# A change to a kernel

A Trainium2 kernel in raw Bass. Each change is traced through the code before it is run; then its result is given, and at the end why.

## The inputs

From the reference program:

~~~python
D_MODEL = 1024
BATCH = 1
SEQ = 1024
DEPTH = 2
HEAD_DIM = 64
GRID_W = 64
RMS_EPS = 1e-6
NEG = -1e30
A_HEADS = 8
B_HEADS = 8
DILATED_BRANCHES = ((128, 1), (512, 4), (2048, 16))
WIN_BLOCK = 128
NA_ROWS = 8
NA_COLS = 16
C_HEADS = 16
Q_LORA = 384
KV_LORA = 128
QK_NOPE = 64
QK_ROPE = 32
V_DIM = 64
ROPE_THETA = 10000.0
Q_BLOCK = 128
T5_BUCKETS = 32
T5_MAX_DIST = 1024
T5_HEADS = max(A_HEADS, C_HEADS)
D_FF = -(-8 * D_MODEL // (3 * 256)) * 256
N_EVEN = (DEPTH + 1) // 2
N_ODD = DEPTH // 2
kernel_name = "hybrid_dilated_natten_mla_encoder"
_drawn_inputs = setup_inputs
def setup_inputs(seed: int = 0) -> dict:
    key = jax.random.key(seed)
    ks = jax.random.split(key, 20)
    f32 = jnp.float32
    def w(k, shape, fan_in):
        return jax.random.normal(k, shape, f32) * (fan_in ** -0.5)
    def gain(k, shape):
        return 1.0 + 0.01 * jax.random.normal(k, shape, f32)
    mix_a_b = (A_HEADS + B_HEADS) * HEAD_DIM
    return {
        "x": jax.random.normal(ks[0], (BATCH, SEQ, D_MODEL), f32),
        "t5_table": 0.1 * jax.random.normal(ks[1], (T5_BUCKETS, T5_HEADS), f32),
        "attn_norm": gain(ks[2], (DEPTH, D_MODEL)),
        "ffn_norm": gain(ks[3], (DEPTH, D_MODEL)),
        "even_w_in": w(ks[4], (N_EVEN, D_MODEL, 3 * mix_a_b), D_MODEL),
        "na_rpb": 0.1 * jax.random.normal(ks[5], (N_EVEN, B_HEADS, 2 * NA_ROWS - 1, 2 * NA_COLS - 1), f32),
        "even_w_out": w(ks[6], (N_EVEN, mix_a_b, D_MODEL), mix_a_b),
        "odd_w_in": w(ks[7], (N_ODD, D_MODEL, Q_LORA + KV_LORA + QK_ROPE), D_MODEL),
        "mla_q_norm": gain(ks[8], (N_ODD, Q_LORA)),
        "mla_w_uq": w(ks[9], (N_ODD, Q_LORA, C_HEADS * (QK_NOPE + QK_ROPE)), Q_LORA),
        "mla_kv_norm": gain(ks[10], (N_ODD, KV_LORA)),
        "mla_w_uk": w(ks[11], (N_ODD, KV_LORA, C_HEADS * QK_NOPE), KV_LORA),
        "mla_w_uv": w(ks[12], (N_ODD, KV_LORA, C_HEADS * V_DIM), KV_LORA),
        "odd_w_out": w(ks[13], (N_ODD, C_HEADS * V_DIM, D_MODEL), C_HEADS * V_DIM),
        "ffn_w_gate": w(ks[14], (DEPTH, D_MODEL, D_FF), D_MODEL),
        "ffn_w_up": w(ks[15], (DEPTH, D_MODEL, D_FF), D_MODEL),
        "ffn_w_down": w(ks[16], (DEPTH, D_FF, D_MODEL), D_FF),
        "final_norm": gain(ks[17], (D_MODEL,)),
    }
def setup_inputs(seed=0):
    import zlib
    import numpy as np
    out = dict(_drawn_inputs(seed))
    spreads = {}
    factors = {'t5_table': 4.676,
     'attn_norm': 8.0,
     'ffn_norm': 5.646,
     'na_rpb': 4.706,
     'mla_q_norm': 8.0,
     'mla_kv_norm': 8.0,
     'final_norm': 5.748}
    for name, (base, spread) in spreads.items():
        noise = np.random.default_rng([zlib.crc32(name.encode()), seed]).standard_normal(out[name].shape)
        drawn = base * np.exp(spread * noise) if base else spread * noise
        out[name] = __import__('jax').numpy.asarray(drawn.astype(out[name].dtype))
    for name, factor in factors.items():
        out[name] = (out[name] * factor).astype(out[name].dtype)
    return out
~~~

## The kernel

This version passes the check below. Parts that the changes do not touch are left out, as marked.

~~~python
from contextlib import ExitStack
import concourse.bass as bass
from concourse import mybir
F32 = mybir.dt.float32
F32R = mybir.dt.float32r
ALU = mybir.AluOpType
ACT = mybir.ActivationFunctionType
P = 128
SEQ = 1024
DM = 1024
KT = DM // P
HALF = SEQ // 2
QB = SEQ // P
HD = 64
# ... lines 15 to 18 left out
QT, KVT, ROPE = 3, 1, 32
UQ = HD + ROPE
C_SCALE = float(UQ) ** -0.5
# ... lines 22 to 28 left out
NSTEP = 2 * QB
PAIRS = 8
TILES = PAIRS * NSTEP
# ... lines 32 to 60 left out
PHASES = [
# ... lines 62 to 70 left out
    ("attn_c", {"st0": 8 * PAIRS, "whi": 2 * PAIRS, "ws": 2 * PAIRS, "sw": QT * PAIRS}),
# ... lines 72 to 86 left out
def at(phase, sem, n, it=0, per=0):
    unit = 16 if sem in DMAS else 1
    v = (BASE[phase].get(sem, 0) + n) * unit
    return v if per == 0 else it * (per * unit) + v
def filler_even(t):
    pair, x = (t - 5) // NSTEP + 1, (t - 5) % NSTEP
# ... lines 93 to 104 stand in the diff
    return ap.rearrange("p (b c) -> p b c", c=P)
def build(nc, x, t5, gains, w_even, rpb, w_even_out, w_odd, w_uq, w_uk, w_uv, w_odd_out, w_gate, w_up,
          w_down, eye, flip, onehot, cos, sin, mask_b, out):
    ctx = ExitStack()
    with ctx:
        def sb(name, shape, dt):
            return ctx.enter_context(nc.sbuf_tensor(name, shape, dt))
        xT = sb("xT", [P, KT * SEQ], F32)
        stage = sb("stage", [P, 2, KT * P], F32)
        row = sb("row", [P, SEQ], F32)
        rstd = sb("rstd", [P, SEQ], F32)
        hT = sb("hT", [P, 2, KT, SEQ], F32R)
        W = sb("W", [P, 2, 2, KT * P], F32R)
        kq = sb("kq", [P, 9, SEQ], F32R)
        vv = sb("vv", [P, QB, 2, P], F32R)
        pt = sb("pt", [P, 6 * SEQ], F32R)
        eye_t = sb("eye_t", [P, P], F32)
        flip_t = sb("flip_t", [P, P], F32)
        ones = sb("ones", [P, P], F32)
        gain = sb("gain", [P, 44], F32)
        eps = sb("eps", [P, 1], F32)
# ... lines 126 to 131 stand in the diff
        PT = pt[:, :].rearrange("p (s k u q) -> p s k u q", s=2, k=QB, u=3)
        act = pt[:, 0:4 * SEQ].rearrange("p (f s t) -> p f s t", f=2, s=2)
        cos_t = stage[:, 1, :]
# ... lines 135 to 142 left out
        park = nc.dram_tensor("park", (P, KT * SEQ), F32, kind="Internal").ap()
        heads = nc.dram_tensor("heads", (DM, SEQ), F32, kind="Internal").ap()
        rel_a = nc.dram_tensor("rel_a", (8, REL), F32, kind="Internal").ap()
        rel_c = nc.dram_tensor("rel_c", (16, REL), F32, kind="Internal").ap()
# ... lines 147 to 153 stand in the diff
        xin = [stage[:, 0, :], stage[:, 1, :], row[:, :], rstd[:, :]]
        def plain(eng):
            eng.sem_inc(S["passed"], 1)
# ... lines 157 to 160 left out
        def even_ops(h):
            return [kq[:, 3 * (h % 3) + j, :] for j in range(3)]
        def latent_ops(h):
            if h % 3 == 0:
# ... lines 165 to 170 stand in the diff
            return a_window(t % QB)
        def even_bank(pair, n):
            return (psS[n // 2][:, n % 2 * HALF:(n % 2 + 1) * HALF] if n < 4 else psD[7 - n]) if pair == 0 else ps_p
        def c_bank(pair, n):
            if pair > 0:
                return ps_p
            return (psS[0][:, 0:HALF], psS[0][:, HALF:SEQ], psS[1][:, 0:HALF], psS[1][:, HALF:SEQ],
                    psT[0], psT[1], psD[3], psD[2])[n]
        block = ctx.enter_context(nc.Block())
        @block.sync
        def _(sp):
# ... lines 182 to 212 left out
            def rel_table(rel, t0, h, head):
                if h >= 2:
                    sp.wait_ge(S["biased"], t0 + QB * (h - 1))
# ... lines 216 to 225 left out
            def store_head(t0, g):
                pair, e, c = g // 8, g // 4 % 2, g % 4 * 256
                sp.wait_ge(S["o_sum"], t0 // 2 + g + 1)
                sp.dma_start(heads[pair * P + e * HD:pair * P + (e + 1) * HD, c:c + 256], o_out[:, g % 2, :])\
                    .then_inc(S[f"od{g % 2}"], 16)
            def early_heads(ph, t0, tiles):
                for b in range(2):
                    sp.wait_ge(S[f"od{b}"], 16 * (t0 // 4 + 4 * (tiles[-1] + 1)))
# ... lines 234 to 239 stand in the diff
            sp.wait_ge(S["pk"], at("load", "pk", 1))
            sp.wait_ge(S["nl"], at("norm_a0", "nl", 16))
# ... lines 242 to 253 stand in the diff
                        even_weights(n)
                if step == 9 and pair < 3:
                    rel_table(rel_a, 0, 2 * pair + 2, 2 * pair + 2)
# ... lines 257 to 262 left out
                if t == (PAIRS - 1) * NSTEP + 6:
                    sp.wait_ge(S["prod"], 6 * PAIRS)
                    early_heads("proj_0", 0, EARLY["proj_0"])
            def proj_weights(ph, w):
                sp.wait_ge(S["ws"], at(ph, "ws", 0))
                if ph == "proj_1":
                    sp.wait_ge(S["r_rot"], 6 * PAIRS)
# ... lines 270 to 289 left out
            load("latent", 4, w_odd[:, 4 * P:4 * P + ROPE].rearrange("(k p) c -> p k c", p=P))
# ... lines 291 to 295 left out
            uq = w_uq.rearrange("(k p) (h c) -> k p h c", p=P, c=UQ)
            def latent_weights(pair):
                sp.wait_ge(S["ws"], at("attn_c", "ws", 2 * pair))
                for k in range(QT):
                    sp.dma_start(stage[:, 0, k * P:(k + 1) * P].rearrange("p (h c) -> p h c", h=2),
                                 uq[k, :, 2 * pair:2 * pair + 2, 0:HD]).then_inc(S["st0"], 16)
                    o = (QT + k) * P
                    sp.dma_start(stage[:, 0, o:o + 2 * ROPE].rearrange("p (h c) -> p h c", h=2),
                                 uq[k, :, 2 * pair:2 * pair + 2, HD:UQ]).then_inc(S["st0"], 16)
                o = 2 * QT * P
# ... lines 306 to 320 stand in the diff
                    rel_table(rel_c, TILES, 2 * pair + 2, 2 * pair + 2)
                if step == 1 and 1 <= pair < PAIRS:
                    rel_table(rel_c, TILES, 2 * pair + 1, 2 * pair + 1)
                if t == (PAIRS - 1) * NSTEP + 6:
                    sp.wait_ge(S["prod"], 14 * PAIRS)
                    sp.wait_ge(S["scored"], TILES + 15 * QB)
# ... lines 327 to 329 left out
            for t in range(QB):
# ... lines 331 to 335 left out
        def _(pool):
# ... lines 337 to 342 left out
            def split(ph, n, w, free, it=0, per=0, cols=KT * P, dmas=1, buf=None, swap=None):
# ... lines 344 to 353 left out
                src, hi, lo = stage[:, b, 0:cols], wslot(w, 0)[:, 0:cols], wslot(w, 1)[:, 0:cols]
                plain(pool)
                pool.tensor_copy(hi, src).then_inc(S["whi"], 1)
                pool.wait_ge(S["whi"], at(ph, "whi", n + 1, it, per))
                pool.tensor_tensor(lo, src, hi.bitcast(F32), ALU.subtract).then_inc(S["ws"], 1)
# ... lines 359 to 364 left out
            def even_split(n, half):
                if half == 0:
                    pool.wait_ge(S[f"st{n % 2}"], at("even", f"st{n % 2}", n // 2 + 1))
                    if n >= 2:
                        pool.wait_ge(S["prod"], 2 * (n - 1))
                half_split("even", n, half, n % 2, n % 2, None)
            def latent_split(pair, half):
                if half == 0:
# ... lines 373 to 377 left out
                    if pair >= 2:
                        pool.wait_ge(S["prod"], 6 * PAIRS + 8 * (pair - 1))
                half_split("attn_c", pair, half, pair % 2, 0, None)
            def normalise(t0, t, window):
                s = score(t)[:, 0:window(t)[1]]
                pool.wait_ge(S["recip"], t0 + t + 1)
                pool.tensor_scalar(s, s, rden[:, t % 4:t % 4 + 1], 1.0, ALU.mult, ALU.mult).then_inc(S["normed"], 1)
            def split_heads(ph, n):
                j = BACK[ph][0][n]
                pool.wait_ge(S["ol0"], at(ph, "ol0", len(EARLY[ph])))
                hi, lo = hT[:, 0, j, :], hT[:, 1, j, :]
                pool.tensor_copy(hi, lo.bitcast(F32)).then_inc(S["eh"], 1)
                pool.wait_ge(S["eh"], at(ph, "eh", n + 1))
                pool.tensor_tensor(lo, lo.bitcast(F32), hi.bitcast(F32), ALU.subtract).then_inc(S["el"], 1)
# ... lines 392 to 426 left out
            for n in range(5):
                split("latent", n, n % 3, ("sc", n - 2, 0) if n >= 3 else None,
                      cols=KT * P if n < 4 else KT * ROPE)
# ... lines 430 to 445 left out
        def _(pe):
            def product(ps, h, ks, wop, rhs, norm=None):
                o = ps[:, h * HALF:(h + 1) * HALF]
                for n, k in enumerate(ks):
                    if norm in BACK:
                        if k in BACK[norm][1]:
                            pe.wait_ge(S["nl"], at(norm, "nl", BACK[norm][1].index(k) + 1))
# ... lines 453 to 499 left out
            def scores(t0, t, window, operands):
                k0, nk, _ = window(t)
# ... lines 502 to 510 left out
                mm.then_inc(S["scored"], 1)
# ... lines 512 to 522 left out
            def values(t0, g, window):
                k0, nk, _ = window(2 * g)
# ... lines 525 to 532 left out
                for j in range(nk // P):
                    for s in range(2):
                        mm = pe.matmul(blocks(ps_o[:, 0:256]), vv[:, k0 // P + j, g // 4 % 2, :],
# ... lines 536 to 538 left out
            def turn_v(t0, pair, h):
                n = t0 // 8 + 2 * pair + h
                pe.wait_ge(S["v_row"], n + 1)
                if h:
                    pe.wait_ge(S["v_lo"], n)
                elif pair:
                    pe.wait_ge(S["v_row"], n + 2)
                for j in range(4):
                    o = h * HALF + j * P
                    mm = pe.transpose(ps_p[:, j * P:(j + 1) * P], row[:, o:o + P], eye_t[:, :])
                mm.then_inc(S["v_turn"], 1)
            def even_product(pair, n, part):
                c, h = n // 2, n % 2
                if part == 0:
                    pe.wait_ge(S["ws"], at("even", "ws", 2 * (3 * pair + c) + 2))
# ... lines 554 to 563 stand in the diff
                for k in range(4 * part, 4 * part + 4):
                    if pair == 0 and c == 0:
                        pe.wait_ge(S["nl"], at("norm_a0", "nl", KT * h + k + 1))
# ... lines 567 to 569 left out
                if part:
                    mm.then_inc(S["prod"], 1)
            def even_operands(h):
                q, kh, kl = even_ops(h)
                return [(q, kh), (q, kl)]
            for n in range(6):
                even_product(0, n, 0)
                even_product(0, n, 1)
            for t in range(-1, TILES + 3):
                pair, step = t // NSTEP, t % NSTEP
# ... lines 580 to 589 stand in the diff
                if t >= 4 and t % 2 == 0:
                    values(0, (t - 4) // 2, window_even)
                if step in (2, 3) and 0 <= pair < PAIRS:
                    turn_v(0, pair, step - 2)
                if filler_even(t):
                    even_product(*filler_even(t))
# ... lines 596 to 606 left out
            def ffn(ph, norm):
                with pe.Fori(0, NFF, 1) as it:
                    for f in range(2):
                        for h, g in FFN_ORDER:
# ... lines 611 to 613 left out
                            sem = "pr" if g else "sl"
                            pe.wait_ge(S[sem], at(ph, sem, 2 * f + h - 1, it, 4))
# ... lines 616 to 648 left out
            for c in range(2, 5):
                pe.wait_ge(S["ws"], at("latent", "ws", c + 1))
                pe.wait_ge(S["raw"], at("latent", "raw", c - 1))
                for h in range(2):
                    mm = product(psS[c % 2], h, range(KT),
                                 lambda s, k, c=c: whalf(c % 3, s, k, P if c < 4 else ROPE), h_of)
                mm.then_inc(S["sc"], 1)
            mean_square("latent", [QT, KVT])
            def c_product(pair, n):
                kind, h = n // 2, n % 2
                if n == (0 if pair else 2):
                    pe.wait_ge(S["ws"], at("attn_c", "ws", 2 * pair + 2))
# ... lines 661 to 674 stand in the diff
                elif kind == 1:
                    pe.wait_ge(S["nl"], at("latent", "nl", 2 * QT))
                ks, off = ((3,), 2 * QT * P) if kind == 0 else ((3,), 2 * QT * P + P) if kind == 3 else \
                    (range(QT), QT * P if kind == 1 else 0)
                o = c_bank(pair, n)
                for i, k in enumerate(ks):
                    j = 0 if kind in (0, 3) else k
                    hi, lo = whalf(pair % 2, 0, j, off=off), whalf(pair % 2, 1, j, off=off)
                    pe.matmul(o, hi, h_of(0, k, h), start=i == 0, stop=False)
                    pe.matmul(o, hi, h_of(1, k, h), start=False, stop=False)
                    mm = pe.matmul(o, lo, h_of(0, k, h), start=False, stop=i == len(ks) - 1)
                mm.then_inc(S["prod"], 1)
            def c_operands(h):
                qh, ql, kh, kl = [x[0:UQ, :] for x in latent_ops(h)]
                return [(qh, kh), (qh, kl), (ql, kh)]
            for n in (2, 3, 0, 1, 4, 5, 6, 7):
                c_product(0, n)
            for t in range(-1, TILES + 3):
                pair, step = t // NSTEP, t % NSTEP
# ... lines 694 to 705 stand in the diff
                if t >= 4 and t % 2 == 0:
                    values(TILES, (t - 4) // 2, window_c)
                if step in (2, 3) and 0 <= pair < PAIRS:
                    turn_v(TILES, pair, step - 2)
                if filler_c(t):
                    c_product(*filler_c(t))
# ... lines 712 to 717 left out
            for t in range(QB):
# ... lines 719 to 727 left out
        def _(sc):
# ... lines 729 to 732 left out
            def root(ph, n, u, h, width):
                sc.wait_ge(S["sqm"], at(ph, "sqm", u))
                sc.activation(rstd[:, h * HALF:(h + 1) * HALF], psD[h][:, :], ACT.Sqrt,
                              bias=eps[:, 0:1], scale=1.0 / width).then_inc(S["sr"], 1)
# ... lines 737 to 740 left out
            def norm(ph, keep=True, park_x=False):
                if ph in AHEAD:
                    for j in range(KT):
# ... lines 744 to 746 left out
                        to = rstd[:, 0:HALF] if j == 0 else row[:, (j % 2) * HALF:(j % 2 + 1) * HALF]
                        sc.activation(to, x3[:, j, 0:HALF], ACT.Square).then_inc(S["sq"], 1)
# ... lines 749 to 772 left out
            def keep_p_hi(t0, t, window):
                nt = window(t)[1] // P
                cut = (nt + 1) // 2
                if t >= 3:
                    sc.wait_ge(S["pv"], t0 // 2 + (t - 3) // 2 + 1)
                for b, (j0, j1) in enumerate(((0, cut), (cut, nt))):
                    sc.wait_ge(S["turned"], 2 * (t0 + t) + b + 1)
                    sc.activation(PT[:, 0, j0:j1, t % 3, :], blocks(psT[b][:, 0:(j1 - j0) * P]), ACT.Copy)\
                        .then_inc(S["p_hi"], 1)
            def keep_o_lo(t0, g):
# ... lines 783 to 785 left out
                sc.activation(o_lo[:, :], ps_o[HD:P, 0:256], ACT.Copy).then_inc(S["o_lo"], 1)
            def keep_v_row(t0, pair, h, bank):
# ... lines 788 to 790 left out
                sc.activation(row[:, h * HALF:(h + 1) * HALF], bank, ACT.Copy).then_inc(S["v_row"], 1)
            def keep_v_hi(t0, pair, h):
# ... lines 793 to 796 left out
                sc.activation(vv[:, 4 * h:4 * h + 4, :, 0:HD],
                              ps_p[:, :].rearrange("p (k e d) -> p k e d", k=4, e=2), ACT.Copy).then_inc(S["v_hi"], 1)
            def even_evict(pair, n):
                c, h = n // 2, n % 2
# ... lines 801 to 819 stand in the diff
                pair, step = t // NSTEP, t % NSTEP
                if t and filler_even(t - 1) and filler_even(t - 1)[2]:
# ... lines 822 to 831 stand in the diff
                late = LATE[ph]
                for b in range(2):
# ... lines 834 to 842 left out
                for j in BACK[ph][1]:
                    if j not in late:
                        sc.wait_ge(S["ol0"], at(ph, "ol0", len(EARLY[ph])))
                    elif j == late[0]:
                        sc.wait_ge(S["ol1"], at(ph, "ol1", len(late)))
                    sc.activation(hT[:, 0, j, :], hT[:, 1, j, :].bitcast(F32), ACT.Copy).then_inc(S["nh"], 1)
            def ffn(ph):
                with sc.Fori(0, NFF, 1) as it:
                    for f in range(2):
                        for h in range(2):
                            c = slice(h * HALF, (h + 1) * HALF)
                            sc.wait_ge(S["sc"], at(ph, "sc", ffn_sc(f, h, 0), it, 8))
                            sc.wait_ge(S["al"], at(ph, "al", 2 * f + h - 1, it, 4))
                            sc.activation(row[:, c], psS[0][:, c], ACT.Silu).then_inc(S["sl"], 1)
                        for h in range(2):
                            c = slice(h * HALF, (h + 1) * HALF)
                            sc.wait_ge(S["pr"], at(ph, "pr", 2 * f + h + 1, it, 4))
                            sc.activation(act[:, f, 0, c], row[:, c], ACT.Copy).then_inc(S["ah"], 1)
# ... lines 861 to 866 left out
            for c in range(5):
                sc.wait_ge(S["sc"], at("latent", "sc", c + 1))
                sc.activation(x3[:, c, :], psS[c % 2][:, :], ACT.Copy).then_inc(S["raw"], 1)
# ... lines 870 to 883 left out
            sc.wait_ge(S["rp"], at("latent", "rp", 4))
            for h in range(3):
# ... lines 886 to 913 stand in the diff
                pair, step = t // NSTEP, t % NSTEP
                if t and filler_c(t - 1):
# ... lines 916 to 925 stand in the diff
            norm("norm_f1")
            ffn("ffn_1")
            norm("last", keep=False)
        @block.vector
        def _(ve):
# ... lines 931 to 939 left out
            for t in range(QB):
                ve.wait_ge(S["xt"], t + 1)
                ve.tensor_copy(x3[:, :, t * P:(t + 1) * P], blocks(psS[t % 2][:, :])).then_inc(S["xc"], 1)
# ... lines 943 to 947 left out
            def scaled(ph, u, h, src, g):
                ve.scalar_tensor_tensor(psD[2 + u % 2][:, :], src[:, h * HALF:(h + 1) * HALF],
                                        gain[:, g:g + 1], rstd[:, h * HALF:(h + 1) * HALF],
                                        ALU.mult, ALU.mult).then_inc(S["nt"], 1)
            def keep_lo(ph, u, j, h):
                c = slice(h * HALF, (h + 1) * HALF)
                ve.wait_ge(S["nh"], at(ph, "nh", u + 1))
                ve.tensor_tensor(hT[:, 1, j, c], psD[2 + u % 2][:, :], hT[:, 0, j, c].bitcast(F32),
                                 ALU.subtract).then_inc(S["nl"], 1)
# ... lines 957 to 971 left out
            def bias_scores(t0, t, window, wide):
                _, nk, off = window(t)
# ... lines 974 to 977 left out
                ve.wait_ge(S["scored"], t0 + t + 1)
# ... lines 979 to 987 left out
            def keep_p_lo(t0, t, window):
                nt = window(t)[1] // P
                cut = (nt + 1) // 2
                for b, (j0, j1) in enumerate(((0, cut), (cut, nt))):
                    ve.wait_ge(S["p_hi"], 2 * (t0 + t) + b + 1)
                    ve.tensor_tensor(PT[:, 1, j0:j1, t % 3, :], blocks(psT[b][:, 0:(j1 - j0) * P]),
                                     PT[:, 0, j0:j1, t % 3, :].bitcast(F32), ALU.subtract).then_inc(S["p_lo"], 1)
            def sum_o(t0, g):
# ... lines 996 to 998 left out
                ve.tensor_tensor(o_out[:, g % 2, :], ps_o[0:HD, 0:256], o_lo[:, :], ALU.add).then_inc(S["o_sum"], 1)
            def keep_v_lo(t0, pair, h):
                ve.wait_ge(S["v_hi"], t0 // 8 + 2 * pair + h + 1)
                v = vv[:, 4 * h:4 * h + 4, :, :]
                ve.tensor_tensor(v[:, :, :, HD:P], ps_p[:, :].rearrange("p (k e d) -> p k e d", k=4, e=2),
# ... lines 1004 to 1023 stand in the diff
                rows = "p (r c) -> p r c"
                off = xT[:, OFF_B:OFF_B + NROW * GRID]
                col = rstd[:, 0:GRID].unsqueeze(1).broadcast_to([P, NROW, GRID])
                ve.tensor_tensor(table(h)[:, 0:NROW * GRID].rearrange(rows, c=GRID),
                                 off.rearrange(rows, c=GRID), col, ALU.add).then_inc(S["b_tab"], 1)
                ve.tensor_tensor(table(h)[:, NROW * GRID:2 * NROW * GRID], off,
                                 rstd[:, GRID:(NROW + 1) * GRID], ALU.add).then_inc(S["b_tab"], 1)
                ve.wait_ge(S["b_tab"], 2 * (h - QB + 1))
            for n in range(4):
                even_evict(0, n)
            for t in range(TILES + 5):
                pair, step = t // NSTEP, t % NSTEP
                if t < TILES:
                    bias_scores(0, t, window_even, t < TILES // 2)
                if t and filler_even(t - 1) and filler_even(t - 1)[2] and filler_even(t - 1)[1] < 4:
                    even_evict(*filler_even(t - 1)[0:2])
                if step in (3, 4) and pair < PAIRS:
                    keep_v_lo(0, pair, step - 3)
                if 2 <= t < TILES + 2:
                    keep_p_lo(0, t - 2, window_even)
# ... lines 1044 to 1051 left out
            def proj(ph):
                for n, j in enumerate(BACK[ph][1]):
                    ve.wait_ge(S["nh"], at(ph, "nh", n + 1))
                    ve.tensor_tensor(hT[:, 1, j, :], hT[:, 1, j, :].bitcast(F32), hT[:, 0, j, :].bitcast(F32),
                                     ALU.subtract).then_inc(S["nl"], 1)
# ... lines 1057 to 1063 left out
            def ffn(ph):
                with ve.Fori(0, NFF, 1) as it:
                    for f in range(2):
                        for h in range(2):
# ... lines 1068 to 1074 left out
                            ve.tensor_tensor(act[:, f, 1, c], row[:, c], act[:, f, 0, c].bitcast(F32),
                                             ALU.subtract).then_inc(S["al"], 1)
# ... lines 1077 to 1089 left out
            def rotate(ph, it, per, src, n, temp):
                plain(ve)
                ve.stream_shuffle(temp[0:n, :], src, swap).then_inc(S["rp"], 1)
                ve.tensor_tensor(psS[0][0:n, :], src, cos_t[0:n, :], ALU.mult).then_inc(S["rp"], 1)
                ve.wait_ge(S["rp"], at(ph, "rp", 2, it, per))
                ve.tensor_tensor(temp[0:n, :], temp[0:n, :], xT[0:n, SIN:SIN + SEQ], ALU.mult)\
# ... lines 1096 to 1100 left out
            rotate("latent", 0, 0, x3[0:ROPE, 4, :], ROPE, x3[0:ROPE, 5, :])
# ... lines 1102 to 1105 left out
            for h in range(3):
                ve.wait_ge(S["kr_hi"], at("latent", "kr_hi", 3))
                kh, kl = latent_ops(h)[2:]
                ve.tensor_tensor(kl[HD:UQ, :], psS[0][0:ROPE, :], kh[HD:UQ, :].bitcast(F32), ALU.subtract)\
                    .then_inc(S["kr_lo"], 1)
            def c_evict(pair, n):
# ... lines 1112 to 1118 stand in the diff
                    ve.scalar_tensor_tensor(rq, rq, C_SCALE, cos_t[0:HD, cols], ALU.mult, ALU.mult)\
# ... lines 1120 to 1142 stand in the diff
                pair, step = t // NSTEP, t % NSTEP
                if t < TILES:
                    bias_scores(TILES, t, window_c, True)
                if t and filler_c(t - 1) and filler_c(t - 1)[1] < 6:
                    c_evict(*filler_c(t - 1))
                if step in (3, 4) and pair < PAIRS:
                    keep_v_lo(TILES, pair, step - 3)
                if 2 <= t < TILES + 2:
                    keep_p_lo(TILES, t - 2, window_c)
# ... lines 1152 to 1159 left out
            for h in range(2):
                reciprocal("last", h, h)
                for j in range(KT):
                    xm = x3[:, j, h * HALF:(h + 1) * HALF]
                    ve.scalar_tensor_tensor(xm, xm, gain[:, 32 + j:33 + j], rstd[:, h * HALF:(h + 1) * HALF],
                                            ALU.mult, ALU.mult).then_inc(S["nt"], 1)
# ... lines 1166 to 1224 left out
~~~

## The check

Each version is built for the chip and then run in the instruction-level simulator with its race detector on. The run must end, and the outputs must be finite and agree with the reference within bounds. A version can fail by a data race, a semaphore race, a deadlock, NaN or inf, wrong values, a read of memory that it has not written, or a refusal by the build. The simulator fills memory that was never written with NaN and refuses most reads of bytes that still belong to an earlier tile.

## Change 1, to the kernel above

~~~diff
--- before.py
+++ after.py
@@ -93,12 +93,17 @@
     if t >= 5 and pair < PAIRS and x < 12:
         return pair, x // 2, x % 2
     return None
-STEPS_C = {0: 0, 1: 1, 2: 2, 4: 3, 5: 4, 6: 5, 8: 6, 9: 7}
+STEPS_C = {0: 0, 1: 1, 3: 2, 5: 3, 7: 4, 8: 6, 9: 5, 10: 7}
 def filler_c(t):
-    pair, x = (t - 7) // NSTEP + 1, (t - 7) % NSTEP
-    if t >= 7 and pair < PAIRS and x in STEPS_C:
+    pair, x = (t - 6) // NSTEP + 1, (t - 6) % NSTEP
+    if t >= 6 and pair < PAIRS and x in STEPS_C:
         return pair, STEPS_C[x]
     return None
+def done_c(pair, n):
+    order = (0, 1, 2, 3, 4, 6, 5, 7) if pair else (2, 3, 0, 1, 4, 5, 6, 7)
+    return 6 * PAIRS + 8 * pair + order.index(n) + 1
+EV0_C, EV1_C = (4, 0, 8, 0, 12, 16), (0, 4, 0, 8, 0, 0)
+EV_EVEN, EV_C = 12 * PAIRS, (16, 8)
 def flipped(ap):
     return ap.rearrange("p (b c) -> p b c", c=P)[:, :, ::-1]
 def blocks(ap):
@@ -126,6 +131,7 @@
         mneg = sb("mneg", [P, 4], F32)
         den = sb("den", [P, 4], F32)
         rden = sb("rden", [P, 4], F32)
+        split_x = sb("split_x", [P, 2, HALF], F32R)
         o_lo = sb("o_lo", [HD, 256], F32)
         o_out = sb("o_out", [HD, 2, 256], F32)
         x3 = xT[:, :].rearrange("p (j t) -> p j t", j=KT)
@@ -147,7 +153,7 @@
         offs = nc.dram_tensor("offs", (8 * 15, PADW), F32, kind="Internal").ap()
         names = sorted({k for _, d in PHASES for k in d}
                        | {"scored", "biased", "exped", "recip", "normed", "turned", "p_hi", "p_lo", "pv", "o_lo", "o_sum",
-                          "od0", "od1", "prod", "k_hi", "k_lo", "q_hi", "q_lo", "r_rot", "r_hi", "r_lo", "v_row",
+                          "od0", "od1", "prod", "ev_hi", "ev_lo", "ev0", "ev1", "r_rot", "v_row",
                           "v_turn", "v_hi", "v_lo", "tb0", "tb1", "offs_in", "mask_in", "b_tab"}
                        | {"const", "setup", "passed", "xl0", "xl1", "xl2", "xl3", "scr", "toh"})
         S = {k: ctx.enter_context(nc.semaphore("s_" + k)) for k in names}
@@ -165,6 +171,9 @@
                 return [kq[:, j, :] for j in range(4)]
             j = 2 + 2 * (h % 3)
             return [hT[:, 0, j, :], hT[:, 1, j, :], hT[:, 0, j + 1, :], hT[:, 1, j + 1, :]]
+        row2 = row[:, :].rearrange("p (s t) -> p s t", s=2).bitcast(F32R)
+        def split_buf(n):
+            return row2 if n in (1, 3) else split_x[:, :, :]
         def window_even(t):
             return a_window(t % QB) if t < TILES // 2 else b_window(t % QB)
         def window_c(t):
@@ -234,6 +243,22 @@
                 for j in tiles:
                     sp.dma_start(hT[:, 1, j, :].bitcast(F32), heads[j * P:(j + 1) * P, :])\
                         .then_inc(S["ol0"], 16)
+            def move_even(pair, n):
+                c, h = n // 2, n % 2
+                cols, b, sem = slice(h * HALF, (h + 1) * HALF), split_buf(n), S[f"ev{n % 2}"]
+                sp.wait_ge(S["ev_lo"], 4 * pair + n + 1)
+                for e in range(2):
+                    q, kh, kl = even_ops(2 * pair + e)
+                    if 2 * pair + e >= 3:
+                        sp.wait_ge(S["scored"], QB * (2 * pair + e - 2))
+                    rows = slice(e * HD, (e + 1) * HD)
+                    if c == 0:
+                        for d in range(2):
+                            sp.dma_start(kh[d * HD:(d + 1) * HD, cols].bitcast(F32), b[rows, 0, :].bitcast(F32)).then_inc(sem, 16)
+                            sp.dma_start(kl[d * HD:(d + 1) * HD, cols].bitcast(F32), b[rows, 1, :].bitcast(F32)).then_inc(sem, 16)
+                    else:
+                        sp.dma_start(q[0:HD, cols].bitcast(F32), b[rows, 0, :].bitcast(F32)).then_inc(sem, 16)
+                        sp.dma_start(q[HD:P, cols].bitcast(F32), b[rows, 1, :].bitcast(F32)).then_inc(sem, 16)
             for n in range(3):
                 even_weights(n)
             sp.wait_ge(S["scr"], 48)
@@ -242,12 +267,16 @@
             rel_table(rel_a, 0, 0, 0)
             rel_table(rel_a, 0, 1, 1)
             sp.dma_start(rstd[:, 0:(NROW + 1) * GRID], mask_b[:, :]).then_inc(S["mask_in"], 16)
+            for n in range(4):
+                move_even(0, n)
             even_weights(3)
             even_weights(4)
             for t in range(TILES + 6):
                 pair, step = t // NSTEP, t % NSTEP
                 if t >= 6 and t % 2 == 0:
                     store_head(0, (t - 6) // 2)
+                if t and filler_even(t - 1) and filler_even(t - 1)[2] and filler_even(t - 1)[1] < 4:
+                    move_even(*filler_even(t - 1)[0:2])
                 if pair < PAIRS - 1 and step in (2, 4, 10):
                     n = 3 * pair + (5 if step == 2 else 6 if step == 4 else 7)
                     if n < 3 * PAIRS:
@@ -306,15 +335,37 @@
                 sp.dma_start(stage[:, 0, o:o + P], w_uk[:, pair * P:(pair + 1) * P]).then_inc(S["st0"], 16)
                 sp.dma_start(stage[:, 0, o + P:o + 2 * P], w_uv[:, pair * P:(pair + 1) * P])\
                     .then_inc(S["st0"], 16)
+            def move_c(pair, n):
+                kind, h = n // 2, n % 2
+                cols, b, sem = slice(h * HALF, (h + 1) * HALF), split_buf(n), S["ev0" if n == 5 else f"ev{n % 2}"]
+                if n == 5:
+                    b = split_x[:, :, :]
+                sp.wait_ge(S["ev_lo"], 4 * PAIRS + 6 * pair + n + 1)
+                for e in range(2):
+                    qh, ql, kh, kl = latent_ops(2 * pair + e)
+                    if 2 * pair + e >= 3:
+                        sp.wait_ge(S["scored"], TILES + QB * (2 * pair + e - 2))
+                    if kind == 0:
+                        rows, to, hi, lo = slice(e * HD, (e + 1) * HD), slice(0, HD), kh, kl
+                    elif kind == 1:
+                        rows, to, hi, lo = slice(e * ROPE, (e + 1) * ROPE), slice(HD, UQ), qh, ql
+                    else:
+                        rows, to, hi, lo = slice(e * HD, (e + 1) * HD), slice(0, HD), qh, ql
+                    sp.dma_start(hi[to, cols].bitcast(F32), b[rows, 0, :].bitcast(F32)).then_inc(sem, 16)
+                    sp.dma_start(lo[to, cols].bitcast(F32), b[rows, 1, :].bitcast(F32)).then_inc(sem, 16)
             latent_weights(0)
             sp.wait_ge(S["kr_lo"], at("latent", "kr_lo", 3))
             rel_table(rel_c, TILES, 0, 0)
             rel_table(rel_c, TILES, 1, 1)
+            for n in range(6):
+                move_c(0, n)
             latent_weights(1)
             for t in range(TILES + 6):
                 pair, step = t // NSTEP, t % NSTEP
                 if t >= 6 and t % 2 == 0:
                     store_head(TILES, (t - 6) // 2)
+                if t and filler_c(t - 1) and filler_c(t - 1)[1] < 6:
+                    move_c(*filler_c(t - 1))
                 if pair < PAIRS - 2 and step == 5:
                     latent_weights(pair + 2)
                 if step == 9 and pair < PAIRS - 1:
@@ -554,10 +605,8 @@
                     if pair:
                         if n == 0:
                             pe.wait_ge(S["v_lo"], 2 * pair)
-                        elif n < 3:
-                            pe.wait_ge(S["k_lo"], 8 * pair + 4 * n)
                         elif n < 5:
-                            pe.wait_ge(S["q_lo"], 4 * pair + 2 * (n - 2))
+                            pe.wait_ge(S["ev_lo"], 4 * pair + n)
                         else:
                             pe.wait_ge(S["v_row"], 2 * pair + 1)
                 o, w = even_bank(pair, n), (3 * pair + c) % 2
@@ -580,10 +629,10 @@
                 if t + 1 < TILES:
                     nxt = (t + 1) // NSTEP
                     if (t + 1) % NSTEP == 0:
-                        pe.wait_ge(S["k_lo"], 8 * nxt + 8)
-                        pe.wait_ge(S["q_lo"], 4 * nxt + 2)
-                    elif (t + 1) % NSTEP == 1:
-                        pe.wait_ge(S["q_lo"], 4 * nxt + 4)
+                        pe.wait_ge(S["ev0"], 16 * 12 * (nxt + 1))
+                        pe.wait_ge(S["ev1"], 16 * (12 * nxt + 8))
+                    elif (t + 1) % NSTEP == 4:
+                        pe.wait_ge(S["ev1"], 16 * 12 * (nxt + 1))
                     scores(0, t + 1, window_even, even_operands)
                 if 2 <= t < TILES + 2:
                     turn_scores(0, t - 2, window_even)
@@ -661,14 +710,14 @@
                 if pair:
                     if n == 0:
                         pe.wait_ge(S["v_lo"], 2 * (PAIRS + pair))
-                    elif n < 3:
-                        pe.wait_ge(S["k_lo"], 8 * PAIRS + 4 * pair + 2 * n)
                     elif n < 5:
-                        pe.wait_ge(S["r_lo"], 4 * pair + 2 * (n - 2))
-                    elif n < 7:
-                        pe.wait_ge(S["q_lo"], 4 * (PAIRS + pair) + 2 * (n - 4))
+                        pe.wait_ge(S["ev_lo"], 4 * PAIRS + 6 * pair + n)
+                    elif n == 6:
+                        pe.wait_ge(S["ev_lo"], 4 * PAIRS + 6 * pair + 5)
+                    elif n == 5:
+                        pe.wait_ge(S["v_row"], 2 * (PAIRS + pair) + 1)
                     else:
-                        pe.wait_ge(S["v_row"], 2 * (PAIRS + pair) + 1)
+                        pe.wait_ge(S["ev_lo"], 4 * PAIRS + 6 * pair + 6)
                 elif kind == 0:
                     pe.wait_ge(S["nl"], at("latent", "nl", 8))
                     pe.wait_ge(S["kr_lo"], at("latent", "kr_lo", 3))
@@ -694,12 +743,10 @@
                 if t + 1 < TILES:
                     nxt = (t + 1) // NSTEP
                     if (t + 1) % NSTEP == 0:
-                        pe.wait_ge(S["k_lo"], 8 * PAIRS + 4 * nxt + 4)
-                        pe.wait_ge(S["r_lo"], 4 * nxt + 2)
-                        pe.wait_ge(S["q_lo"], 4 * (PAIRS + nxt) + 2)
-                    elif (t + 1) % NSTEP == 1:
-                        pe.wait_ge(S["r_lo"], 4 * nxt + 4)
-                        pe.wait_ge(S["q_lo"], 4 * (PAIRS + nxt) + 4)
+                        pe.wait_ge(S["ev0"], 16 * (EV_EVEN + EV_C[0] * nxt + 12))
+                        pe.wait_ge(S["ev1"], 16 * (EV_EVEN + EV_C[1] * (nxt + 1)))
+                    elif (t + 1) % NSTEP == 4:
+                        pe.wait_ge(S["ev0"], 16 * (EV_EVEN + EV_C[0] * (nxt + 1)))
                     scores(TILES, t + 1, window_c, c_operands)
                 if 2 <= t < TILES + 2:
                     turn_scores(TILES, t - 2, window_c)
@@ -801,19 +848,15 @@
                 cols, o = slice(h * HALF, (h + 1) * HALF), even_bank(pair, n)
                 sc.wait_ge(S["prod"], 6 * pair + n + 1)
                 if c == 2:
+                    sc.wait_ge(S["ev1"], 16 * 12 * (pair + 1))
                     keep_v_row(0, pair, h, o)
                     return
-                for e in range(2):
-                    q, kh, _ = even_ops(2 * pair + e)
-                    if 2 * pair + e >= 3:
-                        sc.wait_ge(S["scored"], QB * (2 * pair + e - 2))
-                    if c == 0:
-                        for d in range(2):
-                            sc.activation(kh[d * HD:(d + 1) * HD, cols], o[e * HD:(e + 1) * HD, :], ACT.Copy)\
-                                .then_inc(S["k_hi"], 1)
-                    else:
-                        sc.activation(flipped(q[0:HD, cols]), blocks(o[e * HD:(e + 1) * HD, :]), ACT.Copy,
-                                      scale=HD ** -0.5).then_inc(S["q_hi"], 1)
+                sc.wait_ge(S[f"ev{h}"], 16 * (12 * pair + (8 if c else 0)))
+                to = split_buf(n)[:, 0, :]
+                if c == 0:
+                    sc.activation(to, o, ACT.Copy).then_inc(S["ev_hi"], 1)
+                else:
+                    sc.activation(flipped(to), blocks(o), ACT.Copy, scale=HD ** -0.5).then_inc(S["ev_hi"], 1)
             for n in range(6):
                 even_evict(0, n)
             for t in range(TILES + 5):
@@ -822,10 +865,10 @@
                     even_evict(*filler_even(t - 1)[0:2])
                 if step in (3, 4) and pair < PAIRS:
                     keep_v_hi(0, pair, step - 3)
+                if 2 <= t < TILES + 2:
+                    keep_p_hi(0, t - 2, window_even)
                 if t < TILES:
                     exp_scores(0, t, window_even)
-                if 2 <= t < TILES + 2:
-                    keep_p_hi(0, t - 2, window_even)
                 if t >= 5 and t % 2 == 1:
                     keep_o_lo(0, (t - 5) // 2)
             def gather_heads(ph, t0):
@@ -886,28 +929,27 @@
                 sc.activation(latent_ops(h)[2][HD:UQ, :], psS[0][0:ROPE, :], ACT.Copy)\
                     .then_inc(S["kr_hi"], 1)
             def c_evict(pair, n):
-                kind, h = n // 2, n % 2
-                cols, o = slice(h * HALF, (h + 1) * HALF), c_bank(pair, n)
+                kind, h, o = n // 2, n % 2, c_bank(pair, n)
                 if kind == 1:
                     sc.wait_ge(S["r_rot"], 6 * pair + 3 * h + 3)
                 else:
-                    sc.wait_ge(S["prod"], 6 * PAIRS + 8 * pair + (n + 1 if pair or n > 3 else n + 3))
+                    sc.wait_ge(S["prod"], done_c(pair, n))
                 if kind == 3:
+                    sc.wait_ge(S["ev1"], 16 * (EV_EVEN + EV_C[1] * (pair + 1)))
                     keep_v_row(TILES, pair, h, o)
                     return
-                for e in range(2):
-                    qh, _, kh, _ = latent_ops(2 * pair + e)
-                    if 2 * pair + e >= 3:
-                        sc.wait_ge(S["scored"], TILES + QB * (2 * pair + e - 2))
-                    rows = slice(e * HD, (e + 1) * HD)
-                    if kind == 0:
-                        sc.activation(kh[0:HD, cols], o[rows, :], ACT.Copy).then_inc(S["k_hi"], 1)
-                    elif kind == 1:
-                        sc.activation(flipped(qh[HD:UQ, cols]), blocks(o[e * ROPE:(e + 1) * ROPE, :]), ACT.Copy)\
-                            .then_inc(S["r_hi"], 1)
-                    else:
-                        sc.activation(flipped(qh[0:HD, cols]), blocks(o[rows, :]), ACT.Copy, scale=C_SCALE)\
-                            .then_inc(S["q_hi"], 1)
+                if n in (1, 3):
+                    sc.wait_ge(S["ev1"], 16 * (EV_EVEN + EV_C[1] * pair + EV1_C[n] - 4))
+                    to = row2[:, 0, :]
+                else:
+                    sc.wait_ge(S["ev0"], 16 * (EV_EVEN + EV_C[0] * pair + EV0_C[n] - 4))
+                    to = split_x[:, 0, :]
+                if kind == 0:
+                    sc.activation(to, o, ACT.Copy).then_inc(S["ev_hi"], 1)
+                elif kind == 1:
+                    sc.activation(flipped(to[0:HD, :]), blocks(o[0:HD, :]), ACT.Copy).then_inc(S["ev_hi"], 1)
+                else:
+                    sc.activation(flipped(to), blocks(o), ACT.Copy, scale=C_SCALE).then_inc(S["ev_hi"], 1)
             for n in range(8):
                 c_evict(0, n)
             for t in range(TILES + 5):
@@ -916,10 +958,10 @@
                     c_evict(*filler_c(t - 1))
                 if step in (3, 4) and pair < PAIRS:
                     keep_v_hi(TILES, pair, step - 3)
+                if 2 <= t < TILES + 2:
+                    keep_p_hi(TILES, t - 2, window_c)
                 if t < TILES:
                     exp_scores(TILES, t, window_c)
-                if 2 <= t < TILES + 2:
-                    keep_p_hi(TILES, t - 2, window_c)
                 if t >= 5 and t % 2 == 1:
                     keep_o_lo(TILES, (t - 5) // 2)
             gather_heads("proj_1", TILES)
@@ -1004,20 +1046,14 @@
                                  v[:, :, :, 0:HD].bitcast(F32), ALU.subtract).then_inc(S["v_lo"], 1)
             def even_evict(pair, n):
                 c, h = n // 2, n % 2
-                cols, o = slice(h * HALF, (h + 1) * HALF), even_bank(pair, n)
-                for e in range(2):
-                    q, kh, kl = even_ops(2 * pair + e)
-                    rows = slice(e * HD, (e + 1) * HD)
-                    if c == 0:
-                        for d in range(2):
-                            ve.wait_ge(S["k_hi"], 8 * pair + 4 * h + 2 * e + 2)
-                            ve.tensor_tensor(kl[d * HD:(d + 1) * HD, cols], o[rows, :], kh[0:HD, cols].bitcast(F32),
-                                             ALU.subtract).then_inc(S["k_lo"], 1)
-                    else:
-                        ve.wait_ge(S["q_hi"], 4 * pair + 2 * h + e + 1)
-                        ve.scalar_tensor_tensor(flipped(q[HD:P, cols]), blocks(o[rows, :]), HD ** -0.5,
-                                                flipped(q[0:HD, cols]).bitcast(F32), ALU.mult, ALU.subtract)\
-                            .then_inc(S["q_lo"], 1)
+                o, b = even_bank(pair, n), split_buf(n)
+                ve.wait_ge(S["ev_hi"], 4 * pair + n + 1)
+                if c == 0:
+                    ve.tensor_tensor(b[:, 1, :], o, b[:, 0, :].bitcast(F32), ALU.subtract).then_inc(S["ev_lo"], 1)
+                else:
+                    ve.scalar_tensor_tensor(flipped(b[:, 1, :]), blocks(o), HD ** -0.5,
+                                            flipped(b[:, 0, :]).bitcast(F32), ALU.mult, ALU.subtract)\
+                        .then_inc(S["ev_lo"], 1)
             def build_b(h):
                 ve.wait_ge(S["mask_in"], 16)
                 ve.wait_ge(S["offs_in"], 32 * (h - QB + 1))
@@ -1112,7 +1148,7 @@
                 kind, h = n // 2, n % 2
                 cols, o = slice(h * HALF, (h + 1) * HALF), c_bank(pair, n)
                 if kind == 1:
-                    ve.wait_ge(S["prod"], 6 * PAIRS + 8 * pair + (n + 1 if pair else n - 1))
+                    ve.wait_ge(S["prod"], done_c(pair, n))
                     rq, other = o[0:HD, :], rstd[0:HD, cols]
                     ve.scalar_tensor_tensor(other, o[HD:P, :], C_SCALE, xT[0:HD, SIN + h * HALF:SIN + (h + 1) * HALF],
                                             ALU.mult, ALU.mult).then_inc(S["r_rot"], 1)
@@ -1120,23 +1156,17 @@
                         .then_inc(S["r_rot"], 1)
                     ve.wait_ge(S["r_rot"], 6 * pair + 3 * h + 2)
                     ve.tensor_tensor(rq, rq, other, ALU.add).then_inc(S["r_rot"], 1)
-                for e in range(2):
-                    qh, ql, kh, kl = latent_ops(2 * pair + e)
-                    rows = slice(e * HD, (e + 1) * HD)
-                    if kind == 0:
-                        ve.wait_ge(S["k_hi"], 8 * PAIRS + 4 * pair + 2 * h + e + 1)
-                        ve.tensor_tensor(kl[0:HD, cols], o[rows, :], kh[0:HD, cols].bitcast(F32), ALU.subtract)\
-                            .then_inc(S["k_lo"], 1)
-                    elif kind == 1:
-                        ve.wait_ge(S["r_hi"], 4 * pair + 2 * h + e + 1)
-                        ve.tensor_tensor(flipped(ql[HD:UQ, cols]), blocks(o[e * ROPE:(e + 1) * ROPE, :]),
-                                         flipped(qh[HD:UQ, cols]).bitcast(F32), ALU.subtract)\
-                            .then_inc(S["r_lo"], 1)
-                    else:
-                        ve.wait_ge(S["q_hi"], 4 * (PAIRS + pair) + 2 * h + e + 1)
-                        ve.scalar_tensor_tensor(flipped(ql[0:HD, cols]), blocks(o[rows, :]), C_SCALE,
-                                                flipped(qh[0:HD, cols]).bitcast(F32), ALU.mult, ALU.subtract)\
-                            .then_inc(S["q_lo"], 1)
+                b = row2 if n in (1, 3) else split_x[:, :, :]
+                ve.wait_ge(S["ev_hi"], 4 * PAIRS + 6 * pair + n + 1)
+                if kind == 0:
+                    ve.tensor_tensor(b[:, 1, :], o, b[:, 0, :].bitcast(F32), ALU.subtract).then_inc(S["ev_lo"], 1)
+                elif kind == 1:
+                    ve.tensor_tensor(flipped(b[0:HD, 1, :]), blocks(o[0:HD, :]),
+                                     flipped(b[0:HD, 0, :]).bitcast(F32), ALU.subtract).then_inc(S["ev_lo"], 1)
+                else:
+                    ve.scalar_tensor_tensor(flipped(b[:, 1, :]), blocks(o), C_SCALE,
+                                            flipped(b[:, 0, :]).bitcast(F32), ALU.mult, ALU.subtract)\
+                        .then_inc(S["ev_lo"], 1)
             for n in range(6):
                 c_evict(0, n)
             for t in range(TILES + 5):
~~~

### Trace

1. Hunks in order.
- `STEPS_C`, `filler_c`: fillers start at step 6; order 0,1,2,3,4,6,5,7. `done_c` and EV constants are new.
- `split_x` [128,2,512] F32R, 4096 bytes.
- Semaphores k/q/r hi/lo go; `ev_hi`, `ev_lo`, `ev0`, `ev1` come.
- `row2`, `split_buf`: `row` viewed as a hi/lo pair for n 1 and 3, else `split_x`.
- `move_even`, `move_c`: SP DMAs from the split buffer into kq and hT; called in prologues and loops.
- PE: `even_product`, `c_product` waits; score waits move from step 1 to step 4.
- ScalarE and VectorE evictions write the split buffer; `keep_p_hi` goes before `exp_scores`.

2. Space. xT 32768, stage 8192, row 4096, rstd 4096, hT 65536, W 16384, kq 36864, vv 8192, pt 24576 sum to 200704. Three 512-byte tiles, gain 176, eps 4, mneg/den/rden 48, o_lo 1024 and o_out 2048 bring 205540; `split_x` makes 209636. The SBUF page of the Trainium skill gives about 208 KiB usable. It fits by about 3,100 bytes.

3. Operand legality. ScalarE copies PSUM to SBUF; VectorE takes one PSUM and one SBUF input. The DMAs bitcast both sides to F32, so there is no cast, and each moves through dim 0 with a contiguous row. The hi and lo bits are rounded F32R before the move.

4. Even DMA counts. n=0 issues 2·2·2=8 on ev0, n=2 issues 4; n=1 and n=3 do the same on ev1. A pair totals 12 each. The eviction waits `16 * (12 * pair + (8 if c else 0))`: pair 0 gives 0 then 128; pair 7 gives 1344 then 1472. Can n=3 increments fill a wait meant for n=1? They are issued after `ev_lo` of n=3, which follows `ev_hi`, which follows ev1 reaching the n=1 total. No.

5. C counts. ev0 gets n=0,2,4,5, four each, 16 per pair; ev1 gets n=1,3, 8 per pair. `EV0_C[n] - 4` gives 0,4,8,12 and `EV1_C[n] - 4` gives 0,4. The base is 96 per semaphore, equal to 8·12. `ev_lo` counts evictions 0..5, and n=5 follows n=4 in both orders, since n=6 and 7 do not increment it. Consistent.

6. `done_c`. Pair 0: n=0 needs 3, n=2 needs 1, n=4 needs 5. Pair 1: n=6 needs position 6, n=5 position 7. These equal PE's issue order. For ps_p, n=6 waits `ev_lo` +5, n=5 waits `v_row` +1, n=7 waits `ev_lo` +6; `turn_v` with `elif pair` waits both v rows. Each overwrite follows the last eviction.

7. `row` reuse. Can row2 for n=1 overwrite values that `turn_v` still reads? Product n=0 of the next pair waits `v_lo` of the last, after both turns; n=1's `prod` follows. The other way, `keep_v_row` now waits for all ev1 moves of the pair (12, or 8 in C), so no DMA still reads row. In the prologue, product 1 follows all normalised tiles. Setup uses of row in the left-out lines are not printed.

8. Destinations. Head 2·pair+e from 3 up waits `scored` to QB·(h−2), which is the end of head h−3 in the same slot of three. For pair p, head 2p+1 needs tile 16(p−1)+7, issued at PE iteration +6, before the SP reaches its move at +7. No circle there.

9. Progress in C. PE at t=16p−1 wants ev0 +12: product n=4 at +13, eviction at +14, move at SP +14. Step 4 wants n=5: product at +15, eviction and move at +16. ScalarE's wait for n=5 is on n=4's moves. `keep_p_hi(t-2)` ahead of `exp_scores(t)` needs `turned` of t−2, from PE iteration t, which depends on `exped` of t−2. That stands. Pool's placement of `latent_split` is left out, so whether n=0 one step earlier meets its weights cannot be read.

10. Removed waits: what else did the step-1 waits protect? Old even code: `elif (t + 1) % NSTEP == 1: pe.wait_ge(S["q_lo"], 4 * nxt + 4)`. For pair 0 `even_bank` returns `psS[n // 2][:, n % 2 * HALF:...]` for n<4: n=3 sits in the upper half of psS[1]. The old wait at tile 1 meant n=3 was evicted completely.

11. New even code at t=−1: ev0 ≥ 192 (n=0 and n=2 moved) and ev1 ≥ 128 (n=1 moved). Neither count involves n=3. Its ev1 wait stands at tile 4. ScalarE's eviction of n=3 itself waits ev1 ≥ 128, the same condition that releases PE.

12. At t=0 PE issues `scores(0, 1, ...)`. The score destination and its buffer wait are in left-out lines; with psS two [P,SEQ] buffers and `psS[t % 2]` used elsewhere, tile 1 goes to psS[1]. A double-buffer wait would concern tile t−2, absent for tile 1. The PT layout with `k=QB`, and the window shared with C, suggest that A-head tiles are up to 1024 keys wide, which takes in the upper bank. Then PE writes that bank while ScalarE's `sc.activation(flipped(to), blocks(o), ...)` and VectorE's subtraction for n=3 have nothing ordering them before it.

13. Does some other chain order it? ev0 ≥ 192 comes after `ev_lo` of n=2, and SP issues that move without looking at n=3. VectorE's `bias_scores(0, ...)` follows n=3 in its program, but PE waits on biased only for later tiles as far as can be inferred. ScalarE will usually finish n=3 while n=2's DMAs are landing, but that is timing, not order. The PSUM page says different engines on one bank and quadrant are not arbitrated.

14. The same question in C. n=0..3 are in psS, and the step-0 wait covers ev0 n=0,2,4 and all ev1, so psS is clear. n=5 is in psT[1], written by `turn_scores` at t=2; that follows `normed` of tile 0, hence `biased` of tile 0, which VectorE issues after its prologue evictions. C is ordered.

15. Weighing. Counts, space, row reuse and destinations hold. The weak place is tile 1 of the even phase: psS[1]'s upper bank still holds pair 0's n=3, and the wait that ordered it has moved to tile 4. The reservation is the unseen wait in `scores`. The forecast is a data race on that PSUM bank, PE's write against the n=3 eviction reads.

Verdict before the run: it fails with a data race (chance of passing: 32 in 100).

### Result

The version failed with a data race.

~~~text
PsumBankConflict: PSUM bank conflict (core 0): PE WRITE(psS1) and the earlier DVE READ(psS1) both use PSUM bank 3, partitions 0-31, and nothing orders them: the earlier instruction is DVE instruction #52 and engine PE is only synchronized with DVE instructions through #51.
Prior Instruction I-15585 : DVE TensorScalarPtr wait:S[s_ev_hi]>=4 out=[dt.float32r@row_set+639:[[1024, 128], [128, 4], [-1, 128]]] in=[dt.float32@psS1_set+512:[[1024, 128], [1, 512]], 0.125, dt.float32@row_set+127:[[1024, 128], [128, 4], [-1, 128]]] op0=AluOpType.mult reverse0=False op1=AluOpType.subtract reverse1=False apply_transpose=False is_tensor_scalar_addr=False is_scalar_tensor_tensor=True is_tensor_tensor_scan=False negate_second_output=False  update:S[s_ev_lo]++1
Current Instruction I-2834 :  PE Matmult out=[dt.float32@psS1_set+512:[[1024, 128], [1, 512]]] in=[dt.float32r@kq_set+1536:[[9216, 128], [1, 512]], dt.float32r@kq_set+128:[[9216, 128], [1, 128]]] start_tensor_calc=True stop_tensor_calc=False tile_size=(128, 128) tile_position=(0, 0) 
~~~

## Trying a fix

Steps 10 to 12 found it. The DVE read, `s_ev_hi]>=4` at `psS1_set+512`, is pair 0's n=3; PE's `kq_set+128` is query block 1, tile 1. PE must wait for `ev_lo` 4, which through `ev_hi` covers ScalarE too; only pair 0 evicts from `psS`.

~~~diff
--- before.py
+++ after.py
@@ -632,4 +632,6 @@
                         pe.wait_ge(S["ev0"], 16 * 12 * (nxt + 1))
                         pe.wait_ge(S["ev1"], 16 * (12 * nxt + 8))
+                    elif t == 0:
+                        pe.wait_ge(S["ev_lo"], 4)
                     elif (t + 1) % NSTEP == 4:
                         pe.wait_ge(S["ev1"], 16 * 12 * (nxt + 1))
~~~

The fourth `ev_lo` increment belongs to n=3, and VectorE waits for `ev_hi` 4 before it, so both reads precede tile 1. That eviction needs product 3 and n=1's moves, none of which waits for tile 1, so no circle arises. Later `ev_lo` increments follow on the same engine. C waits for every `psS` eviction at step 0. The main risk is a second fault in C, whose weight splits and row uses are partly left out. Chance of passing: 72 in 100.

The patched version passed the check.

The run confirms that the wait for the fourth `ev_lo` increment closes the reported conflict and that no second fault stops this check; the patched version was not run on a chip. It cures the fault by adding an order at tile 1 of pair 0. The only overlap it removes is that of tile 1 with n=3's eviction; the moves and the later wait at step 4 stay.

## Why change 1 failed

The rule is that two engines need an order between their accesses to one PSUM bank and quadrant; the PSUM page of the Trainium skill states it. Before the change, `pe.wait_ge(S["q_lo"], 4 * nxt + 4)` gave that order at tile 1.

A chip would be harmed whenever the two overlap: the PSUM page gives a collision error with wrong reads, and tile 1 can overwrite unread q values (not run).

The trace in hindsight. The forecast of the trace was right, by the real cause. Steps 10 to 13 decided it, and what they say of the removed wait and the uncovered eviction holds.

Step 12 rested on left-out lines for the destination and the width of tile 1, and step 13 on an inference about `biased`; the message settles both. Step 12 named ScalarE's read as well; the message names DVE's. Step 14's chain through `normed` uses left-out lines, and the passing run reported nothing against it. Step 9's open question about Pool's placement is answered only by the patched version running to its end.

To carry over. When evictions are split into a PSUM read and a later move, and consumer waits are switched to the move's semaphore and postponed, check each dropped wait for a second duty: freeing the PSUM bank that the next matmul overwrites.
